# A change to a kernel

A Trainium2 kernel in raw Bass. Each change is traced through the code before it is run; then its result is given, and at the end why.

## The inputs

From the reference program:

~~~python
D_MODEL = 1024
BATCH = 1
SEQ = 512
DEPTH = 1
D_MIX = D_MODEL
HEAD_DIM = 64
D_ATTN = D_MIX // 2
N_HEADS = D_ATTN // HEAD_DIM
D_CONV = D_MIX - D_ATTN
D_IN = 3 * D_ATTN + 2 * D_CONV
CONV_WIDTH = 31
DILATED_BRANCHES = ((128, 1), (512, 4), (2048, 16))
ATTN_BLOCK = 128
N_GROUPS = 4
EXPERTS_PER_GROUP = 8
N_EXPERTS = N_GROUPS * EXPERTS_PER_GROUP
TOP_K_INNER = 2
D_EXPERT = D_MODEL // 2
MOE_BLOCK = 256
NORM_EPS = 1e-6
N_MOD = 6
CHUNK = 64
Q_BLOCK = 128
N_META = 16
SB_HEADS = 8
SB_HEAD_DIM = 64
GLA_HEADS = 4
GLA_HEAD_DK = 128
GLA_HEAD_DV = 256
GATE_RANK = 16
GATE_TAU = 16.0
D_FF = 2816
CONV_W = 3
N_BRANCHES = 2
EPS = 1e-6
SB_WIDTH = SB_HEADS * SB_HEAD_DIM
GLA_K_WIDTH = GLA_HEADS * GLA_HEAD_DK
GLA_V_WIDTH = GLA_HEADS * GLA_HEAD_DV
IN_WIDTHS = (SB_WIDTH, SB_WIDTH, SB_WIDTH, GLA_K_WIDTH, GLA_K_WIDTH, GLA_V_WIDTH, GLA_V_WIDTH, GATE_RANK, N_BRANCHES * D_MODEL)
_drawn_inputs = setup_inputs
def setup_inputs(seed=0):
    out = dict(first_inputs(seed))
    for name, value in second_inputs(seed + 1).items():
        if name != "x":
            out[name + "_2"] = value
    return out
def setup_inputs(seed=0):
    import zlib
    import numpy as np
    out = dict(_drawn_inputs(seed))
    spreads = {}
    factors = {'b_mod': 2.709,
     'g_norm1': 5.246,
     'conv_b': 8.0,
     'conv_ln_g': 7.401,
     'conv_ln_b': 7.242,
     'g_norm2': 3.135,
     'b_router_group': 8.0,
     'b_router_expert': 7.546,
     'gla_head_norm_2': 4.907,
     'norm_mix_post_2': 3.483,
     'norm_ffn_pre_2': 3.2,
     'conv_b_2': 5.098,
     'norm_ffn_post_2': 4.93}
    for name, (base, spread) in spreads.items():
        noise = np.random.default_rng([zlib.crc32(name.encode()), seed]).standard_normal(out[name].shape)
        drawn = base * np.exp(spread * noise) if base else spread * noise
        out[name] = __import__('jax').numpy.asarray(drawn.astype(out[name].dtype))
    for name, factor in factors.items():
        out[name] = (out[name] * factor).astype(out[name].dtype)
    return out
~~~

## The kernel

This version passes the check below. Parts that the changes do not touch are left out, as marked.

~~~python
import math
from contextlib import ExitStack
import concourse.bass as bass
from concourse import mybir
ALU = mybir.AluOpType
ACT = mybir.ActivationFunctionType
F32 = mybir.dt.float32
I32 = mybir.dt.int32
F32R = mybir.dt.float32r
U32 = mybir.dt.uint32
AX_X = mybir.AxisListType.X
P = 128
D = 1024
KT = D // P
SEQ = 512
TT = SEQ // P
META = 16
L2 = SEQ + META
# ... lines 19 to 48 left out
def columns_chunk(w, c0, width=512):
    def make(slot):
        dst = slot[:, 0:KT * width].rearrange("p (k n) -> p k n", k=KT)
        return dst, w[:, c0:c0 + width].rearrange("(k p) n -> p k n", p=P)
    return make
def build_program(nc, a, out):
    ctx = ExitStack()
    with ctx:
        fixed = 24070
        fixed_mem = ctx.enter_context(nc.sbuf_tensor("fixed", [P, fixed], F32))
        psum = ctx.enter_context(nc.psum_tensor("psum", [P, 8, 512], F32))
# ... lines 60 to 71 left out
        before = region(P)
# ... lines 73 to 102 left out
        with nc.sbuf_tensor("first_block_memory", [P, 14576], F32) as arena:
            g["arena"] = arena
            with nc.sbuf_tensor("token_parts1", [P, 2, KT, SEQ], F32R) as hTP:
# ... lines 106 to 117 left out
        parts.weights = parts_memory[:, tokens2:].rearrange("p (s i n) -> p s i n", s=W_SLOTS, i=2)
        parts.spare = [flat[:, o:o + PIECE2] for o in (4224, 5248, 6272, 7296, 0, 1024, 2048, 3072)]
# ... lines 120 to 131 left out
        g["xP"] = ctx.enter_context(nc.sbuf_tensor("mix_parts", [P, 2, KT, L2], F32R))[:, :, :, :]
# ... lines 133 to 164 left out
class Mods:
# ... lines 166 to 183 left out
    def use(self, eng, c):
        eng.wait_ge(self.arrived[c % MOD_SLOTS], 16 * ((c - 4) // MOD_SLOTS + 1))
        return self.slots[c % MOD_SLOTS].rearrange("p (k n) -> p k n", k=KT)
# ... lines 187 to 194 left out
UW = SHIFTS * TAP_STEPS + SEQ
# ... lines 196 to 205 left out
def input_projection(g):
    nc, a, psum, arena = g["nc"], g["a"], g["psum"], g["arena"]
    mods, parts, small, hTP, res = g["mods"], g["parts1"], g["small"], g["hTP"], g["res"]
# ... lines 209 to 220 left out
    ti, tj = (arena[:, o + i:o + i + SEQ].bitcast(I32) for i in (384, 896))
    tf = arena[:, o + 1408:o + 1408 + SEQ]
# ... lines 223 to 239 left out
    IDLE_BANK, TURN_BANK, COLS_BANK, MOD_BANK, C_BANK = 0, 1, 2, 3, 4
    with ExitStack() as cx:
# ... lines 242 to 250 left out
        ready, taken = sem("projection_in_psum"), sem("projection_taken")
# ... lines 252 to 255 left out
        def _(pool):
# ... lines 257 to 264 left out
            pool.iota(ti, [[-1, SEQ]], base=SEQ - P, channel_multiplier=1).then_inc(iota_ok, 1)
# ... lines 266 to 275 left out
            pool.memset(uT[:, :, TAPS - 1 + SEQ:], 0.0).then_inc(zeroed, 1)
        @block.tensor
        def _(pe):
# ... lines 279 to 298 left out
            for k in range(4, KT):
                mod(k)
                idle_products(g, pe, IDLE_BANK, 1)
# ... lines 302 to 306 left out
            idle_products(g, pe, IDLE_BANK, 2)
            w = [parts.use(pe, n) for n in range(2)]
# ... lines 309 to 319 left out
            for n in range(2, 16):
                w = parts.use(pe, n)
# ... lines 322 to 328 left out
            for j in range(4):
                w = parts.use(pe, IV_AT + j)
# ... lines 331 to 337 left out
        def _(act):
# ... lines 339 to 345 left out
            def take(n):
                act.wait_ge(ready, n + 1)
                src, m = psum[:, n % 4 if n < 16 else 4 + n % 4, :], n % 4
                if n < 4:
                    act.activation(uT[:, m, TAPS - 1:TAPS - 1 + SEQ], src, ACT.Copy).then_inc(taken, 1)
                elif n < 8:
                    act.activation(y[:, m, :], src, ACT.Sigmoid).then_inc(taken, 1)
                elif n < 12:
                    act.activation(qT[:, m, :], src, ACT.Copy, scale=HD ** -0.5).then_inc(taken, 1)
                elif n < 16:
# ... lines 356 to 404 left out
        def _(dve):
# ... lines 406 to 410 left out
            def mod_steps(count):
                for n in range(mod_at[0], min(mod_at[0] + count, 8 * KT)):
                    c, k = 4 + n // KT, n % KT
                    w = mods.use(dve, c)
# ... lines 415 to 419 left out
            def gate(m):
                u = uT[:, m, TAPS - 1:TAPS - 1 + SEQ]
# ... lines 422 to 503 left out
def idle_products(g, pe, bank, count):
    for _ in range(count):
        pe.matmul(g["psum"][:, bank, :], g["ident"], g["constants"], start=True, stop=True)
# ... lines 507 to 515 left out
def attention_and_conv(g):
    nc, a, psum, arena = g["nc"], g["a"], g["psum"], g["arena"]
# ... lines 518 to 534 left out
    S_BANK, T_BANK, O_BANK, L_BANK, C_BANK, M_BANK = 0, 2, 4, 5, 6, 7
# ... lines 536 to 538 left out
    with ExitStack() as cx:
# ... lines 540 to 550 left out
        def _(pe):
# ... lines 552 to 560 left out
            def turn(s):
                i = s % TT
                for r in range(2):
# ... lines 564 to 566 left out
                    for j in range(i + 1):
                        last = pe.transpose(psum[:, T_BANK + r, j * P:(j + 1) * P], sc[:, s % 3, r, j * P:(j + 1) * P], ident)
# ... lines 569 to 577 left out
                            w = v[:, j, h * HD:(h + 1) * HD] if bank == O_BANK else ones[:, 0:HD]
                            last = pe.matmul(psum[HD * r:HD * r + HD, bank, j * P:], w, PT[pair % 2][:, r, j, j * P:],
                                             start=(j == 0), stop=(j == TT - 1))
                last.then_inc(o_ps, 1)
            def conv(n):
                m, step = divmod(n, TAP_STEPS)
                if step == 0:
                    pe.wait_ge(dg, m + 1)
                    pe.wait_ge(shift_in[shift_buffer(m)], 16 * SHIFTS * GROUPS_IN * (2 if m == 3 else 1))
                    if m >= 2:
                        pe.wait_ge(y_done, m - 1)
                for c in range(GROUPS_IN):
                    last = pe.matmul(psum[GROUP * c:GROUP * c + GROUP, C_BANK + m % 2, :], diag[:, m % 2, GROUPS_IN * step + c, :],
                                     shifted[shift_buffer(m)][:, c, SHIFTS * step:SHIFTS * step + SEQ],
                                     start=(step == 0), stop=(step == TAP_STEPS - 1))
                if step == TAP_STEPS - 1:
                    last.then_inc(c_ps, 1)
            def mean():
                pe.wait_ge(y_done, CM)
                for m in range(CM):
                    last = pe.matmul(psum[:, C_BANK, :], ones, y[:, m, :], start=(m == 0), stop=(m == CM - 1))
                last.then_inc(mean_ps, 1)
            def spread():
                for m in range(CM):
                    pe.wait_ge(sq, m + 1)
                    last = pe.matmul(psum[:, M_BANK, :], ones, squares[:, m, :], start=(m == 0), stop=(m == CM - 1))
                last.then_inc(var_ps, 1)
            def mod_rows(i):
                if i == 0:
                    pe.wait_ge(s_sb, 2 * STEPS)
                if i >= 2:
                    pe.wait_ge(rows_sb, i - 1)
# ... lines 610 to 615 stand in the diff
                for n in range(CONV_BY[s], CONV_BY[s + 1]):
                    conv(n)
                if s + 1 < STEPS:
                    scores(s + 1)
                if s >= 3 and (s - 3) % TT == TT - 1:
                    values((s - 3) // TT)
                if s == CONV_END + 1:
                    mean()
                if s == CONV_END + 3:
                    spread()
                if s >= STEPS:
                    mod_rows(2 * (s - STEPS))
# ... lines 628 to 633 stand in the diff
        @block.scalar
        def _(act):
            def exps(s):
                n = (s % TT + 1) * P
                for r in range(2):
                    u = 2 * s + r
                    act.wait_ge(mx, u + 1)
                    act.activation(sc[:, s % 3, r, 0:n], sc[:, s % 3, r, 0:n], ACT.Exp, bias=nmax[:, u:u + 1]).then_inc(e_ok, 1)
            def take_probs(s):
                pair, i = divmod(s, TT)
                if pair >= 2 and i == 0:
                    act.wait_ge(o_ps, pair - 1)
                for r in range(2):
                    act.wait_ge(pt_ps, 2 * s + r + 1)
                    act.activation(PT[pair % 2][:, r, 0:i + 1, i * P:(i + 1) * P],
                                   psum[:, T_BANK + r, 0:(i + 1) * P].rearrange("p (j n) -> p j n", j=i + 1), ACT.Copy).then_inc(pt_sb, 1)
            def take_conv(m):
                act.wait_ge(c_ps, m + 1)
                act.activation(y[:, m, :], psum[:, C_BANK + m % 2, :], ACT.Identity, bias=col(g, "conv_b")[:, m:m + 1]).then_inc(y_done, 1)
            def mod_rows(i):
                row, half = divmod(i, 2)
                out, src = modacc[:, 2048 + 512 * i:2560 + 512 * i], psum[:, S_BANK + half, :]
                if row in (1, 2):
                    act.wait_ge(rows_ps, 2 * row + 2)
                    out = modacc[:, 2048 + D * row:2048 + D * row + D].rearrange("p (k n) -> p n k", k=KT)[:, 64 * half:64 * half + 64, :]
                    src = src.rearrange("p (n k) -> p n k", k=KT)
                else:
                    act.wait_ge(rows_ps, i + 1)
                act.activation(out, src, ACT.Copy).then_inc(rows_sb, 1)
            for s in range(STEPS + 2):
                if s >= 2:
                    take_probs(s - 2)
# ... lines 666 to 683 left out
        def _(dve):
# ... lines 685 to 694 left out
            def scores(s):
                pair, i = divmod(s, TT)
                n = (i + 1) * P
                off = SEQ - n
# ... lines 699 to 746 left out
def output_and_routing(g, sem, dma_sem):
    nc, a, psum, late, dram = g["nc"], g["a"], g["psum"], g["late"], g["dram"]
# ... lines 749 to 799 left out
    ready, taken = sem("mix_in_psum"), sem("mix_taken")
# ... lines 801 to 832 left out
    def route_pe(pe):
# ... lines 834 to 839 left out
                if t:
                    pe.wait_ge(t_sb, 2 * t + half - 1)
                for k in range(4):
                    last = pe.transpose(psum[:, 4 + half, k * P:(k + 1) * P],
                                        h2[:, t, (4 * half + k) * P:(4 * half + k + 1) * P], ident)
                last.then_inc(t_ps, 1)
        def route(t):
            if t == 0:
                pe.wait_ge(loads, 16 * 5)
                pe.wait_ge(wr_ok, 2)
            for k in range(KT):
                if k in (0, 4):
                    pe.wait_ge(t_sb, 2 * t + 1 + k // 4)
                last = pe.matmul(psum[:, 6, t * RL:(t + 1) * RL], h2T[:, k, t * P:(t + 1) * P], wr[:, k, :],
                                 start=(k == 0), stop=(k == KT - 1))
            last.then_inc(r_ps, 1)
        def mixed(k):
            return mixA[:, k, :] if k < 4 else y[:, k - 4, :]
        def mix(i, ks):
            t, n = divmod(i, 2)
            for k in ks:
                last = pe.matmul(psum[:, i % 4, :], mixed(k)[:, t * P:(t + 1) * P], w[n][:, k, :],
                                 start=(k == 0), stop=(k == KT - 1))
            return last
        for i in range(4):
            mix(i, range(4))
        pe.wait_ge(conv_out, CM)
        for i in range(2 * TT):
            t, n = divmod(i, 2)
            if i >= 4:
                pe.wait_ge(taken, i - 3)
                mix(i, range(4))
# ... lines 872 to 877 stand in the diff
        turn(TT - 1)
        route(TT - 1)
        pe.wait_ge(both_ok, 1)
        rows = lambda x: x.rearrange("p t n -> p (t n)")
        pe.matmul(psum[:, 7, 0:P], g["before"], rows(both), start=True, stop=False)
        pe.matmul(psum[:, 7, 0:P], ones, rows(earlier), start=False, stop=True)
        pe.matmul(psum[:, 7, P:P + EXPERTS], ones, both[:, TT - 1, :], start=True, stop=False)
        pe.matmul(psum[:, 7, P:P + EXPERTS], ones, earlier[:, TT - 1, :], start=False, stop=True).then_inc(rank_ps, 1)
        idle_products(g, pe, 0, 2)
    def last_route_pe(pe):
        pe.wait_ge(column_ok, 1)
        pe.matmul(psum[0:1, 6, 0:MORE], expert_col, ident[:, 0:MORE], start=True, stop=True).then_inc(row_ps, 1)
    def route_act(act):
        act.wait_ge(vr, 1)
        act.activation(deviation, variance, ACT.Sqrt).then_inc(rt, 1)
        for m in range(CM):
            act.wait_ge(z_ok, m + 1)
            act.activation(y[:, m, :], y[:, m, :], ACT.Silu, bias=col(g, "conv_ln_b")[:, m:m + 1],
                           scale=col(g, "conv_ln_g")[:, m:m + 1]).then_inc(conv_out, 1)
        act.wait_ge(eps_ok, 1)
        for t in range(TT):
            act.wait_ge(x1, 2 * t + 2)
            act.activation(squares, res[:, t, :], ACT.Square, accum_out=ss[:, t:t + 1]).then_inc(ssq, 1)
            act.wait_ge(ssq, t + 1)
            act.activation(rstd[:, t:t + 1], ss[:, t:t + 1], ACT.Sqrt, bias=eps_col, scale=1.0 / D).then_inc(root, 1)
            for half in range(2):
                act.wait_ge(t_ps, 2 * t + half + 1)
                act.activation(h2T[:, 4 * half:4 * half + 4, t * P:(t + 1) * P],
                               psum[:, 4 + half, :].rearrange("p (k n) -> p k n", k=4), ACT.Copy).then_inc(t_sb, 1)
            act.activation(h2P[:, 0, t, :], h2[:, t, :], ACT.Copy).then_inc(h2_high, 1)
        act.wait_ge(neg_ok, 1)
        for t in range(TT):
# ... lines 910 to 1096 left out
def experts(g):
    nc, psum, dram, late, arena = g["nc"], g["psum"], g["dram"], g["late"], g["arena"]
# ... lines 1099 to 1125 left out
    with ExitStack() as cx:
# ... lines 1127 to 1204 left out
        def _(pe):
# ... lines 1206 to 1269 left out
            def select_first():
                def part_of_tile(u, part, t, bank, lo):
                    for i in range(2):
                        last = pe.matmul(psum[:, bank, lo:lo + BC], h2P[:, i, t, (2 * u + part) * P:(2 * u + part + 1) * P], pick[:, t, :],
# ... lines 1274 to 1433 left out
class Parts:
# ... lines 1435 to 1467 left out
        parts = [self.slot(p, part).rearrange("p (k n) -> p k n", k=k) for part in range(2)]
        return lambda part: parts[part]
    def use(self, pe, p):
        pe.wait_ge(self.low_ok, p + 1)
        return self.by_part(p)
# ... lines 1473 to 1479 left out
        c, _, _, before, _ = self.pieces[p]
        act.wait_ge(self.arrived[c % RAW_SLOTS], 16 * (c // RAW_SLOTS + 1))
        if before in self.done:
# ... lines 1483 to 1486 left out
    def low(self, dve, p):
        if p >= len(self.pieces):
            return
        dve.wait_ge(self.high_ok, p + 1)
        raw, high = self.views(p, 0)
        _, out = self.views(p, 1)
        dve.tensor_tensor(out, raw, high.bitcast(F32), ALU.subtract).then_inc(self.low_ok, 1)
    def new_phase(self):
        self.done, self.raw_done = {}, {}
def columns(w, c0, width=256):
    def make(slot):
        dst = slot[:, 0:KT * width].rearrange("p (k n) -> p k n", k=KT)
        return dst, w[:, c0:c0 + width].rearrange("(k p) n -> p k n", p=P)
    return make
def block_of_rows(w, r0, k, c0, width):
    def make(slot):
        dst = slot[:, 0:k * width].rearrange("p (k n) -> p k n", k=k)
        return dst, w[r0:r0 + k * P, c0:c0 + width].rearrange("(k p) n -> p k n", p=P)
    return make
def later_weights(g):
# ... lines 1507 to 1511 left out
        for cut, k, where, before in cuts:
# ... lines 1513 to 1515 left out
    def cut_of(k0, k, width):
        return lambda raw: raw[:, k0 * width:(k0 + k) * width].rearrange("p (k n) -> p k n", k=k)
# ... lines 1518 to 1553 left out
    assert len(pieces) == UP_AT
    for j in range(FM // 2):
# ... lines 1556 to 1558 left out
        for i in range(2):
            for c in (up, gate):
                n = len(pieces)
                before = n - 4 if n >= UP_AT + 4 else WO_AT + 2 + n - UP_AT
# ... lines 1563 to 1568 left out
MGLA_AT, MSB_AT, GOUT_AT, SBO_AT, WO_AT, UP_AT = 37, 45, 53, 61, 65, 73
DOWN_AT = UP_AT + 2 * FM
# ... lines 1571 to 1574 left out
def turned(pe, out, w, x, lo, width, k_tiles=KT, m0=0):
    for k in range(k_tiles):
        last = three(pe, out, lambda part: w(part)[:, k, m0:m0 + P], lambda part: x(part)[:, k, lo:lo + width],
                     k == 0, k == k_tiles - 1)
    return last
LEAD_GROUP = 32
def lead_rows(pe, g, out, p):
    parts, lead = g["parts"], g["lead"]
    parts.use(pe, p + 1)
# ... lines 1584 to 1597 left out
def combine(g, sem, dma_sem):
    a, psum, rows_memory, dram = g["a"], g["psum"], g["rows_memory"], g["dram"]
    res, meta, ident, small = g["res"], g["meta"], g["ident"], g["small"]
    parts, hnP, lead = g["parts"], g["hnP"], g["lead"]
# ... lines 1602 to 1617 left out
    BANKS = (0, 6, 4, 0, 2)
# ... lines 1619 to 1643 left out
    def place(part, i, half):
        n, c = (P, META + (i - 1) * P) if i else (META, 0)
        return (hnP[:, part, 4 * half:4 * half + 4, c:c + n],
                psum[:, BANKS[i] + half, :].rearrange("p (k n) -> p k n", k=4)[:, :, 0:n])
# ... lines 1648 to 1654 left out
    def finish_dve(dve):
        step = Steps(dve, dstep)
        def add(t):
            dve.wait_ge(mixed_ps, t + 1)
            for half in range(2):
                c = slice(512 * half, 512 * half + 512)
                last = dve.tensor_tensor(res[:, t, c], res[:, t, c], psum[:, BANKS[t + 1] + half, :], ALU.add)
# ... lines 1662 to 1737 left out
            if t < TT:
                first_half(t)
            if t >= 1:
                take(t)
            if t < TT:
                second_half(act, t)
    def finish_pe(pe, n):
        def project(m):
            w = parts.use(pe, Q_AT + m)
            turned(pe, psum[:, 4 + m, 0:HALF], w, lambda part: hnP[:, part], 0, HALF)
        def mix(t):
            bank = BANKS[t + 1]
            pe.wait_ge(y_in[t], 32)
            for k in range(2):
                for half in range(2):
                    pe.matmul(psum[:, bank + half, :], g["weight_diag"][:, 2 * t + k, :], y[:, 2 * t + k, 512 * half:512 * half + 512],
                              start=(k == 0), stop=False)
            if t == 0:
                pe.wait_ge(g["own_sb"], 1)
                pe.wait_ge(g["y_sb"], n + FIRST_MORE)
            for half in range(2):
                rows = slice(BR * half, BR * half + BR)
                last = pe.matmul(psum[:, bank + half, :], g["own_rows"][rows, t * P:(t + 1) * P], g["own_y"][rows, :],
                                 start=False, stop=True)
            last.then_inc(mixed_ps, 1)
        def turn(i):
            n = P if i else META
            src = hn[0:n, i % 2, :] if i else meta[0:n, :]
            pe.wait_ge(hn_ok, i + 1)
            for half in range(2):
                for k in range(4):
                    last = pe.transpose(psum[:, BANKS[i] + half, k * P:k * P + n],
# ... lines 1770 to 1781 stand in the diff
        pe.wait_ge(hn_low, 6)
        project(0)
        turn(3)
        project(1)
        turn(4)
        project(2)
        project(3)
    return prepare_sync, finish_sync, gather, gather_more, finish_pe, prepare_act, finish_act, mix_more, finish_dve
HISTORY = 2
UP_PARTS = ((META - HISTORY, 256 + HISTORY), (META + 256, 256))
Z_AT = {3: 0, 2: 128, 1: 384, 0: 768}
Z_META = 1280
Z_ALL = Z_META + L2
K_ROWS, LATER_KEYS = META + 2 * P, META + 2 * P
def stick_breaking(g):
    nc, a, psum, arena, big = g["nc"], g["a"], g["psum"], g["arena"], g["big"]
    parts, hnP, ones, upto, future = g["parts"], g["hnP"], g["ones"], g["upto"], g["future"]
    sbuf = big[:, 0:2 * Z_ALL].rearrange("p (i n) -> p i n", i=2)
    g["sbT"] = sbT = big[:, 8 * L2:12 * L2].rearrange("p (m n) -> p m n", m=4)
    g["gq"] = gq = big[:, 7656:7656 + 4 * L2].rearrange("p (h n) -> p h n", h=GH)
    q2 = arena[:, 0:8 * L2].rearrange("p (h n) -> p h n", h=HEADS)
    o = 8 * L2
    v = arena[:, o:o + 2560].rearrange("p (t n) -> p t n", t=TT + 1)
    o += 2560
    tail = arena[:, o:o + Z_ALL]
    o += Z_ALL
    zbuf = arena[:, o:o + 3 * Z_ALL].rearrange("p (i n) -> p i n", i=3)
    o += 3 * Z_ALL
    k2 = [src[:, at:at + K_ROWS] for src, at in [(big, 6336 + K_ROWS * n) for n in range(4)] +
          [(big, 2 * Z_ALL), (big, 2 * Z_ALL + K_ROWS), (big, 9768), (arena, o)]]
    x = lambda part: hnP[:, part]
    BANKS = [4, 5, 6, 7, 0, 1, 2, 3]
# ... lines 1814 to 1820 left out
    with ExitStack() as cx:
        sem, dma_sem = g["semaphores"](cx)
        ready, taken, zeroed = sem("sb_projection_in_psum"), sem("sb_projection_taken"), sem("sb_pads_set")
# ... lines 1824 to 1834 left out
        def _(pe):
            for n in range(EARLY):
                pe.nop().then_inc(ready, 1)
            def project(n):
                first, m, i = outputs[n]
                w = parts.use(pe, first + m)
                if n >= 8:
                    pe.wait_ge(taken, n - 7)
                lo, width = columns_of(first, i)
                turned(pe, psum[:, BANKS[n % 8], 0:width], w, x, lo, width).then_inc(ready, 1)
                if i == 1:
                    parts.read_by(first + m, ready, n + 1)
            def project_rows(r):
# ... lines 1848 to 1860 left out
                for j in range(2):
                    w = parts.use(pe, V_AT + 2 * c + j)
# ... lines 1863 to 1871 left out
            def linear_query(h):
                w = parts.use(pe, GQ_AT + h // 2)
# ... lines 1874 to 1876 left out
                turned(pe, psum[:, 6, META:META + HALF], w, x, (h % 2) * HALF, HALF).then_inc(q_ps, 1)
                if h % 2:
                    parts.read_by(GQ_AT + h // 2, q_ps, h + 1)
            def scores(h):
                for n, (i, r, bank, at) in enumerate(PIECES):
# ... lines 1882 to 1886 left out
                    elif i == "x":
                        out, k, q = psum[:, bank, :], k2[h][row, 0:P], q2[row, h, META:]
                    else:
                        t = int(i)
                        lo, first = META + t * P, (0, P, META, META + P)[t]
                        out, k, q = psum[:, bank, at:at + L2 - lo], k2[h][row, first:first + P], q2[row, h, lo:]
                    pe.matmul(out, k, q, start=True, stop=True).then_inc(z_ps, 1)
            def rest(h):
                s = sbuf[:, h % 2, :]
                pe.wait_ge(sp_ok, h + 1)
                for n, i in enumerate(RESTS):
# ... lines 1898 to 1902 left out
                    elif i == "x":
# ... lines 1904 to 1949 left out
        def _(act):
            def take_projection(n):
                first, m, half = outputs[n]
                act.wait_ge(ready, n + 1)
                bank = psum[:, BANKS[n % 8], :]
                lo, width = columns_of(first, half)
                for r in range(2):
                    src, h = bank[HD * r:HD * r + HD, :], 2 * m + r
                    if first == Q_AT:
                        for d in range(2):
                            last = act.activation(q2[HD * d:HD * d + HD, h, lo:lo + width], src[:, 0:width], ACT.Copy, scale=HD ** -0.5)
                    elif half == 0:
# ... lines 1962 to 1993 left out
            def take(h):
                lo = 64 * (h % 2)
                act.wait_ge(pv_ps, 3 * h + 2)
                act.activation(sbT[lo:lo + 64, h // 2, META:], psum[0:HD, 5, :], ACT.Copy).then_inc(pv_sb, 1)
                act.wait_ge(pv_ps, 3 * h + 3)
                act.wait_ge(q_ps, h + 1)
                act.activation(sbT[lo:lo + 64, h // 2, 0:META], psum[0:HD, 6, 0:META], ACT.Copy).then_inc(pv_sb, 1)
# ... lines 2001 to 2024 left out
        def _(dve):
# ... lines 2026 to 2028 left out
            def take_scores(h, n):
# ... lines 2030 to 2036 left out
                elif i == "x":
# ... lines 2038 to 2045 left out
            def add_other_keys(h):
                lo = 64 * (h % 2)
                dve.wait_ge(pv_ps, 3 * h + 2)
                dve.wait_ge(pv_sb, 3 * h + 1)
                out = sbT[lo:lo + 64, h // 2, META:]
# ... lines 2051 to 2061 left out
            def exponent(h, n):
# ... lines 2063 to 2065 left out
                if i == "m":
                    rows, lo, w = META, Z_META, META
                elif i == "x":
                    rows, lo, w = META, Z_META + META, 512
                else:
                    rows, lo, w = P, Z_AT[i], (TT - i) * P
                dve.tensor_tensor(s[0:rows, lo:lo + w], z[0:rows, lo:lo + w], psum[0:rows, bank, 0:w], ALU.subtract).then_inc(arg_ok, 1)
# ... lines 2073 to 2086 left out
            for h in range(HEADS):
# ... lines 2088 to 2098 left out
                elif h % 2 == 0:
# ... lines 2100 to 2105 left out
def gated_linear(g):
    nc, a, psum, arena, big, small = g["nc"], g["a"], g["psum"], g["arena"], g["big"], g["small"]
    parts, hnP, ones, ident = g["parts"], g["hnP"], g["ones"], g["ident"]
# ... lines 2109 to 2141 left out
    BANKS = [0, 1, 2]
# ... lines 2143 to 2159 left out
    with ExitStack() as cx:
        sem, dma_sem = g["semaphores"](cx)
        ready, taken, small_in = sem("gla_projection_in_psum"), sem("gla_projection_taken"), dma_sem("gate_weights_loaded")
# ... lines 2163 to 2185 left out
        def _(pe):
            def bank(n):
                if n >= len(BANKS):
                    pe.wait_ge(taken, n - len(BANKS) + 1)
                return psum[:, BANKS[n % len(BANKS)], :]
            w = parts.use(pe, LR_AT)
            for i in range(2):
                turned(pe, bank(LR + i)[:, 0:HALF], w, x, i * HALF, HALF).then_inc(ready, 1)
# ... lines 2194 to 2200 left out
            for h in range(GH):
                w = parts.use(pe, GK_AT + h)
                for i in range(2):
                    turned(pe, bank(GK + 2 * h + i)[:, 0:HALF], w, x, i * HALF, HALF).then_inc(ready, 1)
                parts.read_by(GK_AT + h, ready, GK + 2 * h + 2)
            pe.wait_ge(taken, 18)
            def level(n, l):
# ... lines 2208 to 2213 left out
                cut = lambda lo, n: slice(lo // share, (lo + n) // share)
# ... lines 2215 to 2222 left out
            def value_rows(r):
                c, t = row_outputs[r]
                if r >= len(BANKS) and row_outputs[r - len(BANKS)][1] == TT:
                    pe.wait_ge(lead_ok, row_outputs[r - len(BANKS)][0] + 1)
# ... lines 2227 to 2233 left out
                for j in range(2):
                    w = parts.use(pe, GV_AT + 2 * c + j)
# ... lines 2236 to 2261 left out
            for c, (c0, n) in enumerate(span):
# ... lines 2263 to 2278 left out
                w = parts.use(pe, GR_AT + c // 2)
                if c:
                    pe.wait_ge(gr_sb, c)
                lo, width = UP_PARTS[c % 2]
                turned(pe, psum[:, 7, 0:width], w, x, lo, width).then_inc(gr_ps, 1)
# ... lines 2284 to 2297 left out
        def _(act):
            step = Steps(act, astep)
            def take(n, dst, rows_, width, scale=1.0, func=ACT.Copy, bias=None):
                act.wait_ge(ready, n + 1)
                kw = {} if bias is None else {"bias": bias}
                act.activation(dst, psum[0:rows_, BANKS[n % 3], 0:width], func, scale=scale, **kw).then_inc(taken, 1)
# ... lines 2304 to 2357 left out
            for c, (c0, n) in enumerate(span):
# ... lines 2359 to 2376 left out
                width = UP_PARTS[c % 2][1]
                act.activation(gr[:, c, 0:width], psum[:, 7, 0:width], ACT.Copy).then_inc(gr_sb, 1)
# ... lines 2379 to 2382 left out
        def _(dve):
# ... lines 2384 to 2390 left out
                step(dve.scalar_tensor_tensor(out=masks[:, l, :], in0=xor, scalar=1.0, in1=g["before"], op0=ALU.is_equal,
                                              op1=ALU.mult))
# ... lines 2393 to 2434 left out
            def add_lead(c):
                n = ROWS + row_outputs.index((c, TT))
                dve.wait_ge(taken, n + 1)
                add_lead_rows(dve, step, v[0:META, TT, c * 256:(c + 1) * 256], psum[:, BANKS[n % 3], 0:256]).then_inc(lead_ok, 1)
# ... lines 2439 to 2504 left out
class PostNorm:
    def __init__(self, g, sem, small_at, meta_first=False):
        self.g, s, self.meta_first = g, g["small"], meta_first
        self.parts = s[:, small_at:small_at + 10].rearrange("p (t n) -> p t n", n=2)
        self.ss, self.rstd = s[:, small_at + 10:small_at + 15], s[:, small_at + 15:small_at + 20]
        self.sq, self.var, self.root, self.added = sem("row_squares"), sem("row_variance"), sem("row_root"), sem("rows_added")
# ... lines 2511 to 2516 left out
        for i, bank in enumerate(banks):
# ... lines 2518 to 2523 left out
    def dve(self, dve, step, t, banks, gain, tmp):
# ... lines 2525 to 2531 left out
        for i, bank in enumerate(banks):
            c = slice(512 * i, 512 * i + 512)
            step(dve.scalar_tensor_tensor(out=tmp[0:n, c], in0=self.g["psum"][0:n, bank, :], scalar=rstd, in1=gain[0:n, c],
                                          op0=ALU.mult, op1=ALU.mult))
        dve.tensor_tensor(rows, rows, tmp[0:n, 0:D], ALU.add).then_inc(self.added, 1)
FFN_BANKS = (2, 0, 3, 1, 4, 5)
WO_ORDER = [(j, n) for n in range(2) for j in range(4)]
WO_FIRST = [(0, 0), (1, 0), (2, 0), (0, 1), (3, 0), (1, 1), (2, 1), (3, 1)]
def mix_and_project(g):
    nc, a, psum, arena, big, small = g["nc"], g["a"], g["psum"], g["arena"], g["big"], g["small"]
    parts, hnP, xP, ident, sbT, oT = g["parts"], g["hnP"], g["xP"], g["ident"], g["sbT"], g["oT"]
# ... lines 2543 to 2552 left out
    BANKS = [0, 1, 2, 3]
    tokens, linear, stick = lambda i: hnP[:, i], lambda i: xP[:, i], lambda i: sbP[:, i]
# ... lines 2555 to 2557 left out
    bank = lambda n: psum[:, BANKS[n % 4], 0:UP_PARTS[n % 2][1]]
    gate_of = lambda n: tmp[:, n % 2, 0:UP_PARTS[n % 2][1]]
    with ExitStack() as cx:
        sem, dma_sem = g["semaphores"](cx)
        loads = dma_sem("mix_gain_loaded")
        ready, gate_ok, taken = sem("mixing_in_psum"), sem("gate_ready"), sem("mixing_taken")
# ... lines 2564 to 2570 left out
        post = PostNorm(g, sem, 360, meta_first=True)
# ... lines 2572 to 2580 left out
        def _(pe):
            def output(n, first, group, x, k_tiles=KT, tiles=1):
                m, i = divmod(n - group, 2)
                p = first + m // tiles
                w = parts.use(pe, p)
                before = n - len(BANKS)
                if before >= GOUT:
                    pe.wait_ge(taken, before - GOUT + 1)
                elif before >= EARLY:
                    pe.wait_ge(gate_ok, before + 1)
                turned(pe, bank(n), w, x, *UP_PARTS[i], k_tiles, (m % tiles) * P).then_inc(ready, 1)
                if i == 1 and m % tiles == tiles - 1:
                    parts.read_by(p, ready, produced(n))
            for n in range(EARLY, GLA):
                output(n, GR_AT, GR, tokens)
            for n in range(GLA, SBG):
                output(n, MGLA_AT, GLA, tokens)
            for n in range(SBG, GOUT):
                output(n, MSB_AT, SBG, tokens)
            pe.wait_ge(o_low, 16)
            for n in range(GOUT, SBO):
                output(n, GOUT_AT, GOUT, linear)
            pe.wait_ge(sb_low, 4)
            for n in range(SBO, END):
                output(n, SBO_AT, SBO, stick, 4, 2)
            pe.wait_ge(taken, END - GOUT)
            def turn(t):
                n = P if t else HISTORY
                pe.wait_ge(hn_ok, t + 1)
                for h in range(2):
                    if t >= 2:
                        pe.wait_ge(hn_low, 2 * (t - 2) + h + 1)
                    for k in range(4):
                        last = pe.transpose(psum[:, 4 + 2 * (t % 2) + h, k * P:k * P + n],
                                            hn[0:n, t % 2, (4 * h + k) * P:(4 * h + k + 1) * P], ident[0:n, 0:n])
                    last.then_inc(hn_ps, 1)
            for t in range(TT + 1):
                if t >= 2:
                    pe.wait_ge(post.added, t - 1)
                cols = token_columns(t - 1) if t else slice(META - HISTORY, META - HISTORY + P)
                for j, n in WO_FIRST if t == 0 else WO_ORDER:
                    if t == 0:
                        pe.wait_ge(m_low, 4 * j + 4)
                    w = parts.use(pe, WO_AT + 4 * n + j)
                    for k in range(2):
                        last = three(pe, psum[:, WB[t % 2][n], :], lambda i: xP[:, i, 2 * j + k, cols],
                                     lambda i: w(i)[:, k, :], j + k == 0, j == 3 and k == 1)
                    if j == 3:
                        last.then_inc(wo_ps, 1)
                if t >= 2:
                    turn(t - 2)
            for p in range(WO_AT, UP_AT):
                parts.read_by(p, wo_ps, 9 + (p - WO_AT) // 4)
            turn(TT - 1)
            pe.wait_ge(hn_low, 6)
            pe.wait_ge(post.added, TT)
            lo, width = UP_PARTS[0]
# ... lines 2638 to 2643 stand in the diff
                if n >= EARLY:
                    act.wait_ge(ready, produced(n))
                act.activation(dst, g["gr"][:, n, 0:UP_PARTS[n % 2][1]] if n < EARLY else bank(n), func).then_inc(gate_ok, 1)
            def high_output(n):
                act.wait_ge(gated, n + 1)
                act.activation(half(xP[:, 0], n), half(oT, n), ACT.Copy).then_inc(o_high, 1)
            for n in range(16):
                if n >= 2:
                    act.wait_ge(gated, n - 1)
                gate(GR + n, gate_of(n), ACT.Silu)
                if n:
                    high_output(n - 1)
                if n % 2 and n > EARLY - 1:
                    parts.high(act, GR_AT + n // 2 + W_SLOTS)
            high_output(15)
            for n in range(16):
                gate(GLA + n, half(sg_gla, n), ACT.Sigmoid)
                if n % 2:
                    parts.high(act, MGLA_AT + n // 2 + W_SLOTS)
            act.wait_ge(o_low, 16)
            for n in range(16):
                gate(SBG + n, half(sg_sb, n), ACT.Sigmoid)
                if n % 2:
                    parts.high(act, MSB_AT + n // 2 + W_SLOTS)
            for k in range(4):
                act.activation(sbP[:, 0, k, :], sbT[:, k, :], ACT.Copy).then_inc(sb_high, 1)
            for m in range(8):
                parts.high(act, GOUT_AT + m + W_SLOTS)
            parts.high(act, WO_AT)
            parts.high(act, WO_AT + 1)
            for n in range(16):
                act.wait_ge(mixed, n + 1)
                act.activation(half(xP[:, 0], n), half(sg_gla, n), ACT.Copy).then_inc(m_high, 1)
# ... lines 2677 to 2681 left out
            def second_half(t):
                rows, n = post.rows(t)
                act.wait_ge(post.added, t + 1)
                act.wait_ge(post.sq, 2 * t + 2)
# ... lines 2686 to 2695 left out
            for t in range(TT + 2):
                if t <= TT:
# ... lines 2698 to 2700 left out
                    post.act(act, t, WB[t % 2], squares)
                    if t == TT:
                        parts.high(act, UP_AT + 2)
                        parts.high(act, UP_AT + 3)
                    second_half(t)
                if t == TT - 1:
                    parts.high(act, UP_AT)
                    parts.high(act, UP_AT + 1)
# ... lines 2709 to 2711 left out
        def _(dve):
# ... lines 2713 to 2740 left out
                dve.tensor_tensor(half(xP[:, 1], n), half(sg_gla, n), half(xP[:, 0], n).bitcast(F32), ALU.subtract).then_inc(m_low, 1)
            for n in range(16):
                dve.wait_ge(gate_ok, SBG + n + 1)
                dve.wait_ge(ready, produced(SBO + n))
                dve.tensor_tensor(half(sg_sb, n), half(sg_sb, n), bank(SBO + n), ALU.mult).then_inc(taken, 1)
                dve.wait_ge(taken, 16 + n + 1)
                dve.tensor_tensor(half(sg_gla, n), half(sg_gla, n), half(sg_sb, n), ALU.add).then_inc(mixed, 1)
                if n:
                    low_mix(n - 1)
                if n % 4 == 0 and n:
                    parts.low(dve, WO_AT + 1 + n // 4)
            low_mix(15)
            parts.low(dve, WO_AT + 5)
            parts.low(dve, WO_AT + 6)
            parts.low(dve, WO_AT + 7)
            dve.wait_ge(loads, 48)
            def rows_out(t):
                rows, n = post.rows(t)
                dve.wait_ge(sq2, t + 1)
                dve.tensor_scalar(ss[0:n, t:t + 1], ss[0:n, t:t + 1], 1.0 / D, EPS, ALU.mult, ALU.add).then_inc(var2, 1)
                dve.wait_ge(root2, t + 1)
                step(dve.reciprocal(rstd[0:n, t:t + 1], rstd[0:n, t:t + 1]))
                if t >= 2:
                    dve.wait_ge(hn_ps, 2 * (t - 1))
                dve.scalar_tensor_tensor(out=hn[0:n, t % 2, :], in0=rows, scalar=rstd[0:n, t:t + 1], in1=gpre[0:n, :],
                                         op0=ALU.mult, op1=ALU.mult).then_inc(hn_ok, 1)
            def low_rows(t):
                for h in range(2):
                    dve.wait_ge(hn_high, 2 * t + h + 1)
                    out, src = place(1, t, h)
                    high, _ = place(0, t, h)
                    dve.tensor_tensor(out, src, high.bitcast(F32), ALU.subtract).then_inc(hn_low, 1)
# ... lines 2773 to 2778 stand in the diff
                    parts.low(dve, UP_AT + 1)
                if t:
                    low_rows(t - 1)
            low_rows(TT)
        @block.sync
        def _(sp):
            sp.dma_start(gain, a["norm_mix_post_2"].to_broadcast([P, D])).then_inc(loads, 16)
            sp.dma_start(gpre, a["norm_ffn_pre_2"].to_broadcast([P, D])).then_inc(loads, 16)
            sp.dma_start(g["meta"][0:HISTORY, :], a["meta_tokens_2"][META - HISTORY:, :]).then_inc(loads, 16)
            parts.load_until(sp, 40)
    parts.new_phase()
def feed_forward(g):
    nc, a, psum, arena, big, small = g["nc"], g["a"], g["psum"], g["arena"], g["big"], g["small"]
    parts, xP, res = g["parts"], g["xP"], g["res"]
    IN_BIG = 20
    products = [big[:, 512 * m:512 * m + 512] for m in range(IN_BIG)]
    products += [g["gt2"][:, 512 * m:512 * m + 512] for m in range(FM - IN_BIG)]
    AHEAD = 8
    prodP = g["hnP"].rearrange("p i k n -> p (i k n)")[:, 0:AHEAD * 2 * SEQ].rearrange("p (s i n) -> p s i n", s=AHEAD, i=2)
    gain, part, squares = (arena[:, o:o + D] for o in (0, D, 2 * D))
    y = arena[:, 3 * D:4 * D].rearrange("p (i n) -> p i n", i=2)
    UP = SEQ + 2
    up = arena[:, 4 * D:4 * D + 2 * UP].rearrange("p (i n) -> p i n", i=2)
    tokens = lambda i: xP[:, i]
    BANKS = FFN_BANKS
    convw = lambda j, m: g["convw2"][:, j * FM + m:j * FM + m + 1]
    with ExitStack() as cx:
        sem, dma_sem = g["semaphores"](cx)
        loads, stored = dma_sem("ffn_gain_loaded"), dma_sem("output_stored")
        ready, taken, dstep = sem("ffn_in_psum"), sem("ffn_taken"), sem("ffn_dve_step")
        conv_ok, act_ok, prod_ok = sem("ffn_conv_ready"), sem("gelu_ready"), sem("product_ready")
        prod_high, prod_low = sem("product_high_parts"), sem("product_low_parts")
        down_read, acc = sem("down_pieces_read"), sem("down_in_psum")
        post = PostNorm(g, sem, 420)
        block = cx.enter_context(nc.Block())
        @block.tensor
        def _(pe):
            def bank(n):
                if n >= 6:
                    if n % 3 < 2:
                        pe.wait_ge(taken, 2 * ((n - 6) // 3) + n % 3 + 1)
                    else:
                        pe.wait_ge(prod_ok, (n - 6) // 3 + 1)
                return psum[:, BANKS[n % 6], :]
            for m in range(FM):
                w = parts.use(pe, UP_AT + 2 * m)
                for i, (lo, width) in enumerate(UP_PARTS):
# ... lines 2826 to 2837 stand in the diff
                w = parts.by_part(DOWN_AT + m)
                for i in range(2):
                    last = three(pe, psum[:, 2 * t + i, :], lambda part: prodP[:, m % AHEAD, part, t * P:(t + 1) * P],
                                 lambda part: w(part)[:, 0, 512 * i:512 * i + 512], m == 0, m == FM - 1)
                return last
            for m in range(FM - 2):
                pe.wait_ge(prod_low, m + 1)
                parts.use(pe, DOWN_AT + m)
                for t in range(TT):
                    last = down(m, t)
                last.then_inc(down_read, 1)
                parts.read_by(DOWN_AT + m, down_read, m + 1)
            pe.wait_ge(prod_low, FM)
            parts.use(pe, DOWN_AT + FM - 1)
            for t in range(TT):
                down(FM - 2, t)
                down(FM - 1, t).then_inc(acc, 1)
        def high_product(act, m):
            if m < FM:
                act.wait_ge(prod_ok, m + 1)
                if m >= AHEAD:
                    act.wait_ge(down_read, m - AHEAD + 1)
                act.activation(prodP[:, m % AHEAD, 0, :], products[m], ACT.Copy).then_inc(prod_high, 1)
        def low_product(dve, m):
            if m < FM:
                dve.wait_ge(prod_high, m + 1)
                dve.tensor_tensor(prodP[:, m % AHEAD, 1, :], products[m], prodP[:, m % AHEAD, 0, :].bitcast(F32),
                                  ALU.subtract).then_inc(prod_low, 1)
        @block.scalar
        def _(act):
            for m in range(FM):
                if m >= 2:
                    act.wait_ge(conv_ok, m - 1)
                at = 0
                for i, (_, width) in enumerate(UP_PARTS):
                    act.wait_ge(ready, 3 * m + i + 1)
                    act.activation(up[:, m % 2, at:at + width], psum[:, BANKS[(3 * m + i) % 6], 0:width], ACT.Copy).then_inc(taken, 1)
                    at += width
                if m:
                    parts.high(act, UP_AT + 2 * m + 3)
                parts.high(act, UP_AT + 2 * m + 4)
                if m:
                    act.wait_ge(conv_ok, m)
                    act.activation(y[:, (m - 1) % 2, :], y[:, (m - 1) % 2, :], ACT.Gelu_apprx_tanh).then_inc(act_ok, 1)
                if 2 <= m < AHEAD + 2:
                    high_product(act, m - 2)
            act.wait_ge(conv_ok, FM)
            act.activation(y[:, (FM - 1) % 2, :], y[:, (FM - 1) % 2, :], ACT.Gelu_apprx_tanh).then_inc(act_ok, 1)
            parts.high(act, UP_AT + 2 * FM + 3)
            for m in range(FM - W_SLOTS):
                parts.high(act, DOWN_AT + W_SLOTS + m)
                high_product(act, AHEAD + m)
            for t in range(TT):
                act.wait_ge(acc, t + 1)
                post.act(act, t, (2 * t, 2 * t + 1), squares)
        @block.vector
        def _(dve):
            step = Steps(dve, dstep)
            def conv(m):
                dve.wait_ge(taken, 2 * m + 2)
                src, dst = up[:, m % 2, :], y[:, m % 2, :]
                if m >= 2:
                    dve.wait_ge(prod_ok, m - 1)
                step(dve.tensor_scalar(dst, src[:, 0:SEQ], convw(0, m), col(g, "conv_b_2")[:, m:m + 1], ALU.mult, ALU.add))
                step(dve.scalar_tensor_tensor(out=dst, in0=src[:, 1:SEQ + 1], scalar=convw(1, m), in1=dst, op0=ALU.mult, op1=ALU.add))
                dve.scalar_tensor_tensor(out=dst, in0=src[:, 2:SEQ + 2], scalar=convw(2, m), in1=dst, op0=ALU.mult,
                                         op1=ALU.add).then_inc(conv_ok, 1)
            def product(m):
# ... lines 2906 to 2912 stand in the diff
                if m:
                    product(m - 1)
                    parts.low(dve, UP_AT + 2 * m + 3)
                parts.low(dve, UP_AT + 2 * m + 4)
                if 2 <= m < AHEAD + 2:
                    low_product(dve, m - 2)
            product(FM - 1)
            parts.low(dve, UP_AT + 2 * FM + 3)
            for m in range(FM - W_SLOTS):
                parts.low(dve, DOWN_AT + W_SLOTS + m)
                low_product(dve, AHEAD + m)
            dve.wait_ge(loads, 16)
            for t in range(TT):
                if t:
                    dve.wait_ge(post.added, t)
                post.dve(dve, step, t, (2 * t, 2 * t + 1), gain, part)
        @block.sync
        def _(sp):
            sp.dma_start(gain, a["norm_ffn_post_2"].to_broadcast([P, D])).then_inc(loads, 16)
            parts.load_until(sp, len(parts.chunks))
            for t in range(TT):
                sp.wait_ge(post.added, t + 1)
                sp.dma_start(g["out"][0, t * P:(t + 1) * P, :], res[:, t, :]).then_inc(stored, 16)
            sp.wait_ge(stored, 16 * TT)
    parts.new_phase()
_INS = ["x", "c", "w_mod", "b_mod", "g_norm1", "w_in", "conv_w", "conv_b", "conv_ln_g", "conv_ln_b", "w_out", "g_norm2",
        "w_router_group", "b_router_group", "w_router_expert", "b_router_expert", "w_exp_gate", "w_exp_up", "w_exp_down",
        "g_final", "meta_tokens_2", "norm_mix_pre_2", "w_in_2", "w_gk_up_2", "b_gk_2", "gla_head_norm_2", "w_sb_out_2",
        "w_gla_out_2", "w_o_2", "norm_mix_post_2", "norm_ffn_pre_2", "w_ffn_up_2", "w_ffn_gate_2", "conv_w_2", "conv_b_2",
        "w_ffn_down_2", "norm_ffn_post_2"]
def kernel(**inputs):
    import numpy as _np
# ... lines 2945 to 2953 left out
    out = nc.dram_tensor("out_0_dram", (1, SEQ, D), _mybir.dt.float32, kind="ExternalOutput").ap()
# ... lines 2955 to 2957 left out
~~~

## The check

Each version is built for the chip and then run in the instruction-level simulator with its race detector on. The run must end, and the outputs must be finite and agree with the reference within bounds. A version can fail by a data race, a semaphore race, a deadlock, NaN or inf, wrong values, a read of memory that it has not written, or a refusal by the build. The simulator fills memory that was never written with NaN and refuses most reads of bytes that still belong to an earlier tile. The race detector takes semaphore waits and drains, with what follows from them, as order. Queue order serves between TensorE's matmuls and transposes, except in the row-tile case below; on another engine it does not order a compute instruction's write after an earlier compute instruction's read, whatever the distance. It also counts as data races, when nothing orders them, two engines on one PSUM bank and 32-partition quadrant, reads included; two matmuls from different row tiles of one tiling mode into one bank and quadrant; and two Pool instructions in which different Q7 cores both read or both write the same 16 partitions, the cores being counted from each operand's start partition. A wait on an engine's compute instruction covers its earlier compute instructions. Most reads of SBUF or PSUM bytes last written under another tensor's name are refused, padding included.

## Change 1, to the kernel above

~~~diff
--- before.py
+++ after.py
@@ -610,6 +610,7 @@
                 pe.matmul(psum[:, S_BANK + i % 2, :], ones, modacc[:, 2048 + 512 * i:2560 + 512 * i], start=True,
                           stop=True).then_inc(rows_ps, 1)
             scores(0)
+            idle_products(g, pe, M_BANK, 2)
             for s in range(STEPS + 2):
                 if s >= 2:
                     turn(s - 2)
@@ -628,6 +629,7 @@
                     mod_rows(2 * (s - STEPS) + 1)
             mod_rows(4)
             mod_rows(5)
+            idle_products(g, pe, T_BANK, 1)
             values(PAIRS - 1)
             mod_rows(6)
             mod_rows(7)
@@ -872,6 +874,8 @@
             if t and n:
                 route(t - 1)
             mix(i, range(4, KT)).then_inc(ready, 1)
+            if i == 2:
+                idle_products(g, pe, 6, 2)
             if t and n == 0:
                 turn(t - 1)
         idle_products(g, pe, 0, 4)
@@ -1770,12 +1774,14 @@
                                         src[:, (4 * half + k) * P:(4 * half + k + 1) * P], ident[0:n, 0:n])
                 last.then_inc(hn_ps, 1)
         pe.wait_ge(g["diag_ok"], 1)
+        idle_products(g, pe, BANKS[4], 4)
         mix(0)
         turn(0)
         mix(1)
         pe.wait_ge(hn_low, 2)
         pe.wait_ge(lead_sb, 2)
         mix(2)
+        idle_products(g, pe, BANKS[4], 2)
         turn(1)
         mix(3)
         turn(2)
@@ -2638,6 +2644,8 @@
             turned(pe, psum[:, FFN_BANKS[0], 0:width], parts.use(pe, UP_AT), linear, lo, width)
             turned(pe, psum[:, FFN_BANKS[2], 0:256], parts.use(pe, UP_AT + 1), linear, META, 256)
             turn(TT)
+            pe.wait_ge(post.added, TT + 1)
+            turned(pe, psum[:, FFN_BANKS[3], 0:width], parts.use(pe, UP_AT + 2), linear, lo, width)
         @block.scalar
         def _(act):
             def gate(n, dst, func):
@@ -2773,6 +2781,8 @@
             for t in range(TT + 1):
                 post.dve(dve, step, t, WB[t % 2], gain, part)
                 dve.wait_ge(post.added, t + 1)
+                if t == TT:
+                    parts.low(dve, UP_AT + 2)
                 rows_out(t)
                 if t == TT - 1:
                     parts.low(dve, UP_AT)
@@ -2826,12 +2836,12 @@
                     n = 3 * m + i
                     if n == 0:
                         pe.nop().then_inc(ready, 1)
-                    else:
+                    elif n != 3:
                         turned(pe, bank(n)[:, 0:width], w, tokens, lo, width).then_inc(ready, 1)
                 parts.read_by(UP_AT + 2 * m, ready, 3 * m + 2)
                 w = parts.use(pe, UP_AT + 2 * m + 1)
                 c = slice(256 if m == 0 else 0, SEQ)
-                turned(pe, bank(3 * m + 2)[:, c], w, tokens, META + c.start, SEQ - c.start).then_inc(ready, 1)
+                turned(pe, bank(3 * m + 2)[:, c], w, tokens, META + c.start, SEQ - c.start).then_inc(ready, 2 if m == 0 else 1)
                 parts.read_by(UP_AT + 2 * m + 1, ready, 3 * m + 3)
             pe.wait_ge(prod_ok, FM)
             def down(m, t):
@@ -2906,7 +2916,6 @@
                 dve.wait_ge(act_ok, m + 1)
                 dve.wait_ge(ready, 3 * m + 3)
                 dve.tensor_tensor(products[m], y[:, m % 2, :], psum[:, BANKS[(3 * m + 2) % 6], :], ALU.mult).then_inc(prod_ok, 1)
-            parts.low(dve, UP_AT + 2)
             parts.low(dve, UP_AT + 3)
             for m in range(FM):
                 conv(m)
~~~

### Trace

1. Hunks in order.
 - attention PE: two idle products into `M_BANK` (7) after `scores(0)`.
 - attention PE: one idle product into `T_BANK` (2) between `mod_rows(5)` and `values(PAIRS - 1)`.
 - `route_pe`: two idle products into bank 6 at `i == 2`.
 - `finish_pe`: four idle products into `BANKS[4]` before `mix(0)`, two more after `mix(2)`.
 - mix PE: a wait on `post.added` at `TT + 1`, then a projection of piece `UP_AT + 2` into `FFN_BANKS[3]`.
 - mix DVE: `parts.low(dve, UP_AT + 2)` at `t == TT`.
 - feed_forward PE: n = 3 is skipped, and the n = 2 product increments `ready` by 2.
 - feed_forward DVE: its `low(UP_AT + 2)` goes.

2. Bank 7 in attention. `psum[:, C_BANK + m % 2, :]` with `C_BANK` 6 makes bank 7 the conv bank of odd m, and later `M_BANK`. Could an idle product spoil a conv group? The idle products precede the whole loop, so on TensorE they precede every `conv(n)`. Conv's step 0 has `start=True`, so nothing carries over. The only ACT reader of bank 7 here, `take_conv(1)`, waits for `c_ps >= 2`, which follows those matmuls. The input projection also used bank 7 (`4 + n % 4`), but under its own `ExitStack` in an earlier function. The line that closes that block is left out.

3. Bank 2 after `mod_rows(5)`. The last reader is ACT's `take_probs(STEPS - 1)`, r = 0. The PE's `mod_rows(5)` waits `rows_sb >= 4`, so ACT's `mod_rows(3)` is complete. ACT calls `take_probs(s - 2)` first in trip s, and s = STEPS + 1 takes STEPS - 1. The PE issues `mod_rows(2)` and `mod_rows(3)` in its own trip STEPS + 1, after `turn(STEPS - 1)`. If ACT mirrors this, its fourth `rows_sb` increment follows `take_probs(STEPS - 1)`, and a wait on it covers that read. ACT's calls of `mod_rows` stand in lines left out. `values` writes banks 4 and 5, `mod_rows` banks 0 and 1, so nothing reads the idle result.

4. Bank 6 in `route_pe`. At i = 2, t = 1 and n = 0, so `route(0)` has not run; it first runs at i = 3. Its first matmul has `start=True`, and each later `route(t)` also starts its own columns, one group after another. The former content of bank 6 is the conv mean. Before the loop the PE waits `conv_out >= CM`; each Silu waits `z_ok`, and normalisation by the mean precedes `z_ok` on DVE. So the mean's read is ordered before the idle products. No read of bank 6 is due before `r_ps`. Closed by `pe.wait_ge(conv_out, CM)`.

5. Bank `BANKS[4]` in combine: `BANKS = (0, 6, 4, 0, 2)` gives bank 2. `mix(3)` takes banks 2 and 3 with `start=(k == 0)`, on the same engine after both idle groups, so its sums survive. `turn(0)` takes 0 and 1, `mix(0)` 6 and 7, `mix(1)` 4 and 5, `mix(2)` 0 and 1. DVE's `add(t)` reads bank 2 only for t = 3, behind `mixed_ps >= 4`.
 Can bank 2 still be under evacuation by the experts when the first four run? The printed wait before them is `diag_ok`; the `y_sb` wait comes inside `mix(0)`, later. The experts' bank map and the place that calls `finish_pe` are left out, so no conflict is shown, but this is the least supported access.
 The operands `g["ident"]` and `g["constants"]`: ident is still used by `turn` here; the extent of constants is left out.

6. Early projection: bank. n = 3 gives `BANKS[3 % 6]` = `FFN_BANKS[3]` = 1, so feed_forward reads the bank that was written. Who else holds bank 1? The post norm of t uses `WB[t % 2]`, for t = 4 `WB[0]`. The definition of WB is left out, but the wait for `post.added >= 5` covers all five tiles: `post.dve` increments `added` once per t after the PSUM reads that feed it, and its scale needs ACT's squares of the same banks. `turn` uses only banks 4 to 7. Bank 1 is free under any assignment of WB.

7. Early projection: tokens. `UP_PARTS[0]` is (14, 258), columns 14 to 271 of xP. `hn_low >= 6` covers `low_rows` 0, 1 and 2: the history and tokens 0 to 255, columns up to 271. `low_rows` 3 and 4 write from column 272 on. The same wait already stands before the projection into `FFN_BANKS[0]`.

8. Early projection: weights. `parts.use` waits `low_ok >= UP_AT + 3`. DVE's order is `low(UP_AT)` and `low(UP_AT + 1)` at t = 3, then `low(UP_AT + 2)` at t = 4, and feed_forward now starts with `UP_AT + 3`. The count stays in piece order and each piece is made once.
 Is there a cycle? DVE's low waits for ACT's `high(UP_AT + 2)`, which ACT issues after `post.act(TT)` and before `second_half(TT)`. That high needs the chunk and the release of `before = WO_AT + 4`, recorded as `wo_ps` at 9 + 4 // 4 = 10. Five trips of two increments give exactly 10, all before `turn(TT - 1)` on the PE. DVE has passed `post.added >= 5` and then only waits on ACT, and ACT does not need `rows_out(4)` before that high. `turn(TT)` then needs `hn_ok` 5, which follows this low. No cycle.

9. `ready` in feed_forward. The nop gives 1, n = 1 gives 2, n = 2 gives 4, n = 3 nothing, n = 4 gives 5, n = 5 gives 6: the old totals from 4 on. ACT at m = 1, i = 0 waits for 4 and reads bank 1, complete since the previous phase. `product(0)` waits for 3 and sees the jump to 4 only when n = 2 completes, so no increment arrives early. `read_by(UP_AT + 2, ready, 5)` is met by n = 4, the last reader of that piece. `bank(9)` waits `taken >= 3`, ACT's copy of n = 3.

10. Is an increment of 2 legal on a matmul? The Trainium skill's overview gives compute semaphores as incremented by 1, and every printed compute increment is 1; `for n in range(EARLY): pe.nop().then_inc(ready, 1)` even repeats one. That supports a refusal as a possibility. The `then_inc` call takes a count, though, and no printed line rejects 2. This stays an open doubt.

11. Does bank 1 keep its data into feed_forward? Its first writes are n = 1 into bank 0 and n = 2 into bank 3. Bank 1 is next written by n = 9, after `taken >= 3`. The `bank(3)` call that is skipped has no wait, as n < 6. The removed low took no other wait away; `low(UP_AT + 3)` keeps its own `high_ok`.

12. Weighing. The FFN move is consistent in bank, columns, counts and slots. The idle products in attention and routing meet ordered banks as far as the lines show. The doubts are the idle products of combine in bank 2 (possible race B, ordering left out) and the increment of 2 (possible refusal H). Neither is shown to fail. The riskiest new access is the write of bank 1 before the phase ends, closed by `pe.wait_ge(post.added, TT + 1)`. The forecast is a pass with moderate confidence.

Verdict before the run: it passes the check (chance of passing: 66 in 100).

### Result

The version passed the check. It also gave the right result on a Trainium2 chip.

## Why change 1 passed

A near version failed with a semaphore race:

~~~text
SemaphoreRace: PE (I-14447) increments semaphore 226:ffn_in_psum from 3 to 4 and is not ordered after Activation (I-16613)'s wait for it >= 2, which can be met by PE (I-14420) (incremented it to 2) and also by this update: on hardware the wait may pass after either.
~~~

From that version to this one:

~~~diff
--- before.py
+++ after.py
@@ -2835,12 +2835,12 @@
                 for i, (lo, width) in enumerate(UP_PARTS):
                     n = 3 * m + i
-                    if n in (0, 3):
+                    if n == 0:
                         pe.nop().then_inc(ready, 1)
-                    else:
+                    elif n != 3:
                         turned(pe, bank(n)[:, 0:width], w, tokens, lo, width).then_inc(ready, 1)
                 parts.read_by(UP_AT + 2 * m, ready, 3 * m + 2)
                 w = parts.use(pe, UP_AT + 2 * m + 1)
                 c = slice(256 if m == 0 else 0, SEQ)
-                turned(pe, bank(3 * m + 2)[:, c], w, tokens, META + c.start, SEQ - c.start).then_inc(ready, 1)
+                turned(pe, bank(3 * m + 2)[:, c], w, tokens, META + c.start, SEQ - c.start).then_inc(ready, 2 if m == 0 else 1)
                 parts.read_by(UP_AT + 2 * m + 1, ready, 3 * m + 3)
             pe.wait_ge(prod_ok, FM)
~~~

The easiest place to break was the count of `ready` once product n = 3 had left feed_forward. ACT still waits for 2 before it copies n = 1 and for 4 before it copies n = 3, and DVE waits for 3 in `product(0)`, so some instruction must supply the missing increment.

Here that is the n = 2 product, through `.then_inc(ready, 2 if m == 0 else 1)`. The count goes 1 (nop), 2 (n = 1), 4 (n = 2), and each of the last two steps belongs to a matmul. The value 4 also covers the early n = 3 product, since PE matmuls complete in program order.

The near version supplied it with `if n in (0, 3): pe.nop().then_inc(ready, 1)`. In program order that version counts 1 (n = 0 nop), 2 (n = 1), 3 (n = 2), 4 (n = 3 nop). So the message's PE I-14447, going from 3 to 4, is the n = 3 nop; it is able to meet ACT's wait for 2, which I-14420, the increment of n = 1, is meant to meet. The deciding rule is the Trainium skill's PSUM page: a nop runs on the sequencer, which waits only for dispatch, so its increment is no completion signal. With the n = 0 nop it could make 2 while n = 1 was still writing bank 0. The remaining nop is harmless: it precedes every other increment, and n = 0 was computed in the previous phase.

The trace in hindsight. The forecast was right. Step 9 decided it: it recounts `ready` as 1, 2, 4, 5, 6 and has the jump to 4 arriving "only when n = 2 completes". It does not name the nop alternative that the near version tried.

Step 2 is wrong in one detail: it calls `take_conv(1)` the only ACT reader of bank 7, and `take_conv(3)` reads that bank too, later and behind `c_ps >= 4`.

Step 3 rested on ACT's `mod_rows` calls, step 4 on the lines that set `z_ok`, step 5 on the experts' bank use, all left out. The result settles step 10: an increment of 2 on a matmul is accepted by the build, and the run on the chip gave the right result. The pass also shows that the race detector found no conflict in step 5's bank 2.

To carry over. When a matmul product moves to an earlier phase and its semaphore increment must still be counted, check that the replacement increment sits on a matmul rather than on a nop behind matmuls in flight, since a nop that is ordered neither after a lower wait nor after the increments which that wait counts can meet it early.
